# A change to a kernel

A Trainium2 kernel in raw Bass. Each change is traced through the code before it is run; then its result is given, and at the end why.

## The inputs

From the reference program:

~~~python
D_MODEL = 1024
BATCH = 1
SEQ = 1024
DEPTH = 2
GRID_W = 64
CTX_LEN = 256
NORM_EPS = 1e-6
ROPE_BASE = 10000.0
Q_BLOCK = 128
MLA_HEADS = 6
MLA_Q_RANK = 256
MLA_KV_RANK = 128
MLA_NOPE = 64
MLA_ROPE = 32
MLA_V = 64
MLA_WIDTH = MLA_HEADS * MLA_V
MLA_SCALE = (MLA_NOPE + MLA_ROPE) ** -0.5
SWA_HEADS = 6
SWA_KV_HEADS = 2
SWA_REP = SWA_HEADS // SWA_KV_HEADS
SWA_HEAD_DIM = 64
SWA_WINDOW = 128
SWA_WIDTH = SWA_HEADS * SWA_HEAD_DIM
SWA_SCALE = SWA_HEAD_DIM ** -0.5
CONV_CH = 256
CONV_K = 3
MIX_WIDTH = MLA_WIDTH + SWA_WIDTH + CONV_CH
IN_SPLITS = (MLA_Q_RANK, MLA_KV_RANK, MLA_ROPE, SWA_WIDTH, SWA_KV_HEADS * SWA_HEAD_DIM, SWA_KV_HEADS * SWA_HEAD_DIM, CONV_CH, CONV_CH, CONV_CH)
IN_WIDTH = sum(IN_SPLITS)
N_EXPERTS = 16
EXPERT_FF = 512
EC_CAPACITY_FACTOR = 2
N_MOD = 6
DEPTH_2 = 1
CHUNK = 64
PLE_DIM = 256
ROPE_THETA = 10000.0
GLA_HEADS = 4
GLA_WIDTH = D_MODEL // 2
GLA_DK = GLA_WIDTH // 2 // GLA_HEADS
GLA_DV = GLA_WIDTH // GLA_HEADS
GLA_GATE_RANK = 16
def setup_inputs(seed=0):
    out = dict(first_inputs(seed))
    for name, value in second_inputs(seed + 1).items():
        if name != "x":
            out[name + "_2"] = value
    return out
def setup_inputs(seed=0):
    import zlib
    import numpy as np
    out = dict(_drawn_inputs(seed))
    spreads = {}
    factors = {'norm1_g': 4.116,
     'mla_q_norm_g': 8.0,
     'mla_kv_norm_g': 8.0,
     'swa_sink': 8.0,
     'norm2_g': 4.761,
     'b_a_2': 2.957,
     'lam_q2_2': 8.0,
     'lam_k2_2': 8.0,
     'norm_ple_2': 3.056}
    for name, (base, spread) in spreads.items():
        noise = np.random.default_rng([zlib.crc32(name.encode()), seed]).standard_normal(out[name].shape)
        drawn = base * np.exp(spread * noise) if base else spread * noise
        out[name] = __import__('jax').numpy.asarray(drawn.astype(out[name].dtype))
    for name, factor in factors.items():
        out[name] = (out[name] * factor).astype(out[name].dtype)
    return out
~~~

## The kernel

This version passes the check below. Parts that the changes do not touch are left out, as marked.

~~~python
from contextlib import ExitStack, contextmanager
import math
import numpy as np
import concourse.bass as bass
from concourse import mybir
F32 = mybir.dt.float32
F32R = mybir.dt.float32r
BF16 = mybir.dt.bfloat16
U32 = mybir.dt.uint32
I32 = mybir.dt.int32
ALU = mybir.AluOpType
ACT = mybir.ActivationFunctionType
AX = mybir.AxisListType
P = 128
D = 1024
KD = D // P
# ... lines 17 to 22 left out
NE, FF = 16, 512
CAP_L, CAP_C = 2 * NLAT // NE, 2 * NCTX // NE
SLOTS = CAP_L + CAP_C
# ... lines 26 to 33 left out
HT0 = XT0 + KD * NTS
# ... lines 35 to 38 left out
SEL0 = ARENA - 160
def sl(i, n=1):
    return bass.ds(i, n)
# ... lines 42 to 45 left out
        self.eng, self.sem, self.n, self.base = eng, sem, 0, 0
# ... lines 47 to 55 left out
        self.rows = dram("rows", NT, D)
        self.shares = dram("shares", EARLY_SHARES, P, NLAT)
        self.moe = [dram(f"moe{l}", NT, D) for l in range(LAYERS)]
        self.arena_at, self.tensors = (nc.sbuf_base + 31) // 32 * 32, {}
        ctx.enter_context(nc.sbuf_tensor("arena", [P, ARENA], F32))
        self.psum = ctx.enter_context(nc.psum_tensor("psum", [P, 8 * 512], F32))
        self.bank = [self.psum[:, 512 * b:512 * (b + 1)] for b in range(8)]
        self.pools = [[ctx.enter_context(nc.semaphore(f"stage{k}_{i}")) for i in range(48)] for k in range(2)]
        self.swdge = [[ctx.enter_context(nc.semaphore(f"rows{l}_{i}")) for i in range(11)] for l in range(LAYERS)]
# ... lines 65 to 67 left out
        self.ident = const("ident", [P, P])
# ... lines 69 to 84 left out
        for r0, r1 in ((XT0, HT0), (HT0, PR0), (PR0, ARENA)):
# ... lines 86 to 104 left out
    def part(self, off, *shape):
        return self.at(off, *shape, dt=F32R)
    def keep_busy(self, pe, n, bank=7):
        for _ in range(n):
            pe.matmul(self.bank[bank][:, 0:3 * P], self.bmask[:, 2 * P:3 * P], self.bmask[:, 0:3 * P],
                      start=True, stop=True, skip_group_check=True)
    @contextmanager
    def stage(self):
        nc = self.nc
        mine, before = self.pools[self.turn % 2], self.pools[(self.turn + 1) % 2]
        left = list(mine)
        with nc.Block(no_gpsimd_drain=True) as block:
            if self.turn:
                @block.gpsimd
                def _(pool):
                    pool.sem_clear(range(before[0].num, before[-1].num + 1))
            yield block, (lambda n=1: left.pop(0) if n == 1 else [left.pop(0) for _ in range(n)])
        self.turn += 1
# ... lines 123 to 129 left out
    ring = k.at(wring, 2, KT * wide)
# ... lines 131 to 137 left out
        def _(sp):
            if before:
                before(sp, pre)
            def body(i, first, js=(0, 1)):
                for j in js:
                    if not first:
                        sp.wait_ge(full[j * C + C - 1], i)
                    sp.dma_start(ring[:, j, :], w_tile(2 * i + j)).then_inc(loaded[j], 16)
            halves(sp, M, body)
# ... lines 147 to 179 left out
            def _(act):
                drain(act, "act")
        if "dve" in engines:
            @block.vector
            def _(dve):
                drain(dve, "dve")
# ... lines 186 to 191 left out
def pick(T, m, t0, n, rows=slice(0, P)):
# ... lines 193 to 195 left out
def tile_of(W, m):
    if isinstance(m, int):
        return W[m]
    return W[sl(m)].rearrange("a p n -> p (a n)")
class Modulation:
    GROUPS, G = 12, 4
    def __init__(self, k, l, sem, ring, rows, banks, columns, groups, slots=4):
        self.k, self.l, self.range, self.slots = k, l, groups, slots
        self.ring, self.rows = k.at(ring, slots, KD * 512), k.at(rows, 2, 512)
        self.banks, self.columns = banks, columns
        self.loaded, self.made, self.taken, self.turned, self.own = sem(slots), sem(), sem(), sem(), sem()
# ... lines 207 to 214 left out
        for kt in range(KD):
# ... lines 216 to 237 left out
        at = l * 6 * KD
# ... lines 239 to 249 left out
        self.m, self.first, self.n = m, first, len(m.range)
# ... lines 251 to 271 left out
        def _(sp):
            sp.dma_start(x[:, :], a["cond"]).then_inc(ld2, 16)
            sp.dma_start(k.ident[:, :], a["ident"]).then_inc(ld, 16)
            sp.dma_start(k.vec[:, :], a["vec"]).then_inc(ld, 16)
            sp.dma_start(k.bmask[:, :], a["band_mask"]).then_inc(ld, 16)
            for g in range(6):
                m.load_one(sp, g)
            sp.dma_start(k.at(XN0, KD, NT), a["x"]).then_inc(xin, 16)
            sp.wait_ge(xin, 16)
        @block.tensor
        def _(pe):
            pe.wait_ge(cond_set, 2)
            pe.wait_ge(ld, 48)
            for g in range(6):
                m.multiply_one(pe, g)
                if g:
                    m.turn_one(pe, g - 1)
            m.turn_one(pe, 5)
        @block.scalar
        def _(act):
            act.wait_ge(ld2, 16)
            act.activation(e[:, :], x[:, :], ACT.Exp, scale=-1.0).then_inc(ex, 1)
            for g in range(6):
                m.take_one(act, g)
# ... lines 296 to 319 left out
    def __init__(self, k, sem, src, dst, KT, chunks, gain, shift, at_, width=D, each=False, parts=None,
                 parked=None, banks=range(8)):
        self.k, self.src, self.dst, self.gain, self.shift, self.width = k, src, dst, gain, shift, width
# ... lines 323 to 332 left out
        sq, rs, src, dst, work, upto = self.sq, self.rs, self.src, self.dst, self.work, self.upto
# ... lines 334 to 353 left out
        for c, (t0, n, kts) in enumerate(work):
# ... lines 355 to 360 left out
        for c, (t0, n, kts) in enumerate(self.work if self.parts else []):
# ... lines 362 to 381 left out
        k, rs, src, dst = self.k, self.rs, self.src, self.dst
        link = Links(dve, self.own)
        for c, (t0, n, kts) in enumerate(self.work):
# ... lines 385 to 408 left out
        self.src, self.KT, self.chunks, self.parts = src, KT, chunks, parts
# ... lines 410 to 432 left out
def norm(k, src, dst, KT, chunks, gain, shift, at_=FREE0, width=D, each=False):
# ... lines 434 to 440 left out
    def __init__(self, k, sem, src, chunks, gain, parts, ring, r, banks, first=None, width=D, slots=8, place=lambda c, kt: KD * c + kt + 1):
        self.RING, self.place = slots, place
        self.k, self.src, self.chunks, self.gain, self.parts, self.width = k, src, chunks, gain, parts, width
        self.sq, self.r, self.banks = k.at(ring, self.RING, 512), r, banks
        self.first = first
# ... lines 446 to 449 left out
        for kt in kts:
# ... lines 451 to 453 left out
        for kt in kts:
# ... lines 455 to 485 left out
        bank = lambda w: self.k.bank[self.banks[self.sums_of * c + w]][:, 0:n]
# ... lines 487 to 513 left out
    raw, lo, hi = k.at(wring, 2, D), k.part(wring, 2, D), k.part(whi, 2, D)
    with k.stage() as (block, sem):
        loaded, full, free = sem(2), sem(4), sem(4)
        w_hi, w_lo, sent = sem(), sem(), sem()
        S = scaled(sem)
# ... lines 519 to 521 left out
        def _(sp):
            for n in range(M):
                if n >= 2:
                    sp.wait_ge(full[2 * (n % 2) + 1], n // 2)
                sp.dma_start(raw[:, n % 2, :], w_tile(n)).then_inc(loaded[n % 2], 16)
                if sync_work:
                    sync_work(sp, n, S, sent)
# ... lines 529 to 553 left out
        def _(pool):
            S.pool(pool)
# ... lines 556 to 611 left out
    raw, lo = k.at(wring, 2, W), k.part(wring, 2, W)
    hi = k.part(wring + 2 * W if whi is None else whi, 2, W)
    with k.stage() as (block, sem):
        loaded, full, free = sem(2), sem(2 * C), sem(2 * C)
        w_hi, w_lo, pre = sem(), sem(), sem()
# ... lines 617 to 622 left out
        def _(sp):
            for n in range(M):
                j = n % 2
                if n >= 2:
                    sp.wait_ge(full[j * C + C - 1], n // 2)
                sp.dma_start(raw[:, j, :], w_tile(n)).then_inc(loaded[j], 16)
                if n == 1:
                    if before:
                        before(sp, pre)
                if extra and n:
                    extra.sync(sp, n)
# ... lines 634 to 672 left out
        def _(act):
            def split(n):
                act.wait_ge(loaded[n % 2], 16 * (n // 2) + 16)
                if n >= 2:
                    act.wait_ge(full[n % 2 * C + C - 1], n // 2)
                act.activation(hi[:, n % 2, :], raw[:, n % 2, :], ACT.Copy).then_inc(w_hi, 1)
            drain(act, "act", split)
        @block.vector
        def _(dve):
            def split(n):
                dve.wait_ge(w_hi, n + 1)
                dve.tensor_tensor(lo[:, n % 2, :], raw[:, n % 2, :], hi[:, n % 2, :].bitcast(F32), ALU.subtract).then_inc(w_lo, 1)
            drain(dve, "dve", split)
            if extra:
                extra.m.finish(dve)
# ... lines 688 to 698 left out
    turned = [SK, SQ, SQ + 1, SQ + 2]
# ... lines 700 to 702 left out
        ld, swapped, used, tfull, own, z, y = [sem() for _ in range(7)]
        @block.sync
        def _(sp):
            for dst, src in ((cos, "swa_cos"), (sin, "swa_sin"), (mcos, "mla_cos"), (msin, "mla_sin"), (swap, "swap32")):
                sp.dma_start(dst, k.a[src]).then_inc(ld, 16)
# ... lines 708 to 720 left out
        def _(act):
            for g in range(3):
                act.wait_ge(tfull, g + 1)
                n = min(4, NT // P - 4 * g)
                act.activation(SV[:, 8 * g:8 * g + 2 * n, 0:64], k.bank[g][:, 0:n * P].rearrange("p (a b) -> p a b", b=64), ACT.Copy)
        @block.gpsimd
        def _(pool):
            pool.memset(SV[:, :, 64:P], 1.0)
            for f in range(2):
                t0 = seq[0][0]
                pool.tensor_tensor(PR[:, CC + f, t0:NT], PR[:, CC + f, t0:NT], PR[:, CU + f, t0:NT], ALU.mult).then_inc(z, 1)
            for f in range(2):
                pool.wait_ge(y, f + 1)
                t0 = seq[0][0]
                pool.tensor_tensor(MIX[:, 6 + f, t0:NT], PR[:, CU + f, t0:NT], PR[:, CB + f, t0:NT], ALU.mult)
# ... lines 736 to 787 left out
    half = lambda g: slice(64 * g, 64 * g + 64)
    sums = lambda n: k.bank[6 + n % 2][:, 0:H * WIDE].rearrange("p (h c) -> p h c", c=WIDE)
    with k.stage() as (block, sem):
        k_hi, k_lo, q_hi, q_lo, s_full, nb_set, p_set, sk_set, own = [sem() for _ in range(9)]
        t_full, pt_a, pt_b, pv_done, args_set, o_out, blank, backed, placed = [sem() for _ in range(9)]
# ... lines 793 to 823 left out
            def turned(u):
                pe.wait_ge(p_set, u + 1)
                if u:
                    pe.wait_ge(pt_a, u)
                    pe.wait_ge(pt_b, second(u)) if second(u) else None
                for t in range(tiles(u)):
                    mm = pe.transpose(k.bank[4 + t // 4][:, (t % 4) * P:(t % 4 + 1) * P], pr[:, u % 2, t * P:(t + 1) * P], k.ident[:, :])
                    if t == min(4, tiles(u)) - 1 or t == 4:
                        mm.then_inc(t_full, 1)
# ... lines 833 to 864 left out
        def _(pool):
            for g in range(2):
                pool.memset(klo[half(1 - g), g, :].bitcast(F32), 0.0).then_inc(blank, 1)
# ... lines 868 to 989 left out
        k_in, q_in, v_in, tab_in, full, turned, ones_set, ready = [sem() for _ in range(8)]
        out = {"act": sem(), "dve": sem()}
        @block.sync
        def _(sp):
            sp.dma_start(wk, k.a["w_uk"][l].rearrange("m p n -> p m n")).then_inc(k_in, 16)
            sp.dma_start(wq, k.a["w_uq"][l].rearrange("m p (k n) -> p m k n", k=2)).then_inc(q_in, 16)
            sp.dma_start(table, k.a["kr_table"]).then_inc(tab_in, 16)
            sp.dma_start(wv, k.a["w_uv"][l]).then_inc(v_in, 16)
# ... lines 998 to 1054 left out
        def _(pool):
            pool.memset(V[:, :, 64:P], 1.0).then_inc(ones_set, 1)
            pool.wait_ge(ones_set, 1)
            for y, x in enumerate(rotated):
                kind, m, t0, n = items[x]
                pool.wait_ge(turned, y + 1)
                pool.wait_ge(out["dve"], upto("dve", x))
                pool.tensor_tensor(QT[64:96, m, t0:t0 + n], QT[64:96, m, t0:t0 + n], tmp[64:96, y % 3, :], ALU.add).then_inc(ready, 1)
def latent_attention(k, l, with_ctx):
    QT, KT, V, MIX = k.at(XT0, 6, NT), k.at(KT0, 6, NT), k.at(V0, NT // P * 6, P), k.at(HT0, KD, NT)
    H, R, LAG, ROW = 6, 4, 2, MLA_ROW
# ... lines 1066 to 1085 left out
    S_BANK, C_BANK, O_BANK, M_BANK = (0, 1, 2), (3, 4), (5, 6), 7
# ... lines 1087 to 1094 left out
        lo, hi, last = upto[mine[0]], upto[mine[-1] + 1], units[u][3] - 2
        cut = lambda x: lo + min(hi - lo, -(-(hi - lo) * min(x, last) // last))
# ... lines 1097 to 1102 left out
        c_full, p_set, d_done, rec_set, o_out, own = [sem() for _ in range(6)]
# ... lines 1104 to 1262 left out
def residual(k, M, KT, chunks, w_tile, rhs, gate, before=None, wring=FREE0, make=None, put=None, beside=None):
# ... lines 1264 to 1274 left out
def token_parts(k, hi, lo, stride=NT, t1=0):
# ... lines 1276 to 1288 left out
def project_in(k, l, with_ctx):
    X, PR, MIX = k.at(XN0, KD, NT), k.at(PR0, 15, NT), k.at(HT0, KD, NT)
# ... lines 1291 to 1306 left out
    M = len(order)
# ... lines 1308 to 1311 left out
    first = 0 if with_ctx else NCTX
    q_parts = [(0, NCTX), (NCTX, 512), (NCTX + 512, 512)] if with_ctx else [(NCTX, 512), (NCTX + 512, 512)]
    at = {m: n for n, m in enumerate(order)}
    KV_SUMS, TURN, Q_SUMS = 3, 5, 6
    last = 3 * ((M - 1) % 2) + 2
    acc = k.moe[l] if with_ctx else k.moe[l][NCTX:NT, :]
    shifts = k.mods[:, l * 6 * KD:l * 6 * KD + KD, :]
    with k.stage() as (block, sem):
        loaded, full, free, w_hi, w_lo = sem(2), sem(6), sem(6), sem(), sem()
# ... lines 1321 to 1323 left out
        turned, own_sv, z, y = sem(), sem(), sem(), sem()
        zeroed, cleared = k.swdge[l][6], sem()
        S = Scaled(k, sem, lambda kt, t0, n: X[:, kt, t0:t0 + n], ALL, gain, parts, PR0, r, (6, 7, 6), slots=16,
                   place=lambda c, kt: 2 * kt + c + 1 if c < 2 else 2 * KD + kt + 1)
# ... lines 1328 to 1596 left out
    with_ctx = l < LAYERS - 1
# ... lines 1598 to 1603 left out
def selected(k):
    s = k.at(SEL0, 8, NE)
    return s[:, 0, :].bitcast(U32), s[:, 1, :].bitcast(U32), s[:, 2, :], s[:, 3, :]
def route(k, l, with_ctx):
# ... lines 1608 to 1617 left out
    rows = [k.at(p, D) for p in (o + wide_o + 4 * D, o + wide_o + 5 * D, o + 3600)]
# ... lines 1619 to 1621 left out
    rl, rc, al, ac = selected(k)
# ... lines 1623 to 1629 left out
    SUM, AFF, BACK, LISTS = 3, 2, 2, (4, 5, 3)
# ... lines 1631 to 1637 left out
    with k.stage() as (block, sem):
# ... lines 1639 to 1641 left out
        sub, ex, aff, afft, top, back, own, late, turned = [sem() for _ in range(9)]
# ... lines 1643 to 1660 left out
                    sp.dma_start(to[:, 0:4096], tile_of(k.a["w_gate"], l * NE + j)).then_inc(w_gu, 16)
                    sp.dma_start(to[:, 4096:8192], tile_of(k.a["w_up"], l * NE + j)).then_inc(w_gu, 16)
                    sp.dma_start(to[:, 8192:12288], tile_of(k.a["w_down"], l * NE + j)).then_inc(w_d, 16)
# ... lines 1664 to 1841 left out
        def _(pool):
            for m, t in enumerate(tiles):
                w = 1 if t < CT else 0
                if m == 0:
                    pool.wait_ge(sh_out, 2 * len(sets))
                pool.wait_ge(row_out, 2 * m + 2)
                pool.tensor_tensor(rows[m % 3], rows[m % 3], SH[:, w, :], ALU.add).then_inc(added, 1)
        @block.vector
        def _(dve):
# ... lines 1851 to 1872 left out
            sums = k.bank[SUM][:, 32 * t_first:32 * NT // P].rearrange("p (t e) -> p t e", e=32)
            dve.tensor_scalar(r.rearrange("p (t a) -> p t a", a=1), sums[:, :, NE:NE + 1], 1.0 / D, EPS, ALU.mult, ALU.add).then_inc(meaned, 1)
# ... lines 1875 to 1883 left out
            dve.tensor_tensor(s, s, wide(st[:, 0, 0:n]), ALU.subtract).then_inc(sub, 1)
# ... lines 1885 to 1893 left out
            for c0 in range(0, CAP_L, 8):
# ... lines 1895 to 1897 left out
                link(dve.max_index(idx[rows_, c0:c0 + 8].bitcast(U32), v8, w))
                if c0 + 8 < CAP_L:
                    link(dve.match_replace(w, v8, w, -1.0))
            if with_ctx:
                link(dve.tensor_copy(idxf[ctx_rows, 0:CAP_C], idx[ctx_rows, 0:CAP_C].bitcast(U32)))
            dve.tensor_copy(idxf[0:32 + NE, :], idx[0:32 + NE, :].bitcast(U32)).then_inc(top, 1)
            dve.wait_ge(turned, 1)
            front, back_, b0 = k.bank[LISTS[0]], k.bank[LISTS[1]], k.bank[BACK]
            dve.tensor_copy(later, back_[:, 0:2 * NE]).then_inc(late, 1)
            if with_ctx:
                dve.tensor_copy(rc[0:CAP_C, :], k.bank[LISTS[2]][0:CAP_C, 0:NE])
                dve.tensor_copy(ac[0:CAP_C, :], k.bank[LISTS[2]][0:CAP_C, NE:2 * NE])
            dve.wait_ge(back, 1)
            link(dve.tensor_copy(al, b0[:, NE:2 * NE]))
            link(dve.tensor_scalar(best[:, 0, :], b0[:, 0:NE], float(W2), None, ALU.add))
            link(dve.tensor_tensor(best[:, 1, :], front[:, NE:2 * NE], al, ALU.is_ge))
            link(dve.tensor_tensor(al, front[:, NE:2 * NE], al, ALU.max))
            link(dve.tensor_tensor(best[:, 2, :], front[:, 0:NE], best[:, 0, :], ALU.subtract))
            link(dve.tensor_tensor(best[:, 2, :], best[:, 2, :], best[:, 1, :], ALU.mult))
            link(dve.tensor_tensor(best[:, 2, :], best[:, 2, :], best[:, 0, :], ALU.add))
# ... lines 1918 to 1924 stand in the diff
    side = (0, 1) if with_ctx else (1, 0)
    xg, xc = k.at(o, 2, D), k.at(o + 2 * D, 2, D)
    xgT = k.at(o + 4 * D, 2, KD, SLOTS)
    hid = k.at(o + 4 * D + 2 * KD * SLOTS, 2, 4, SLOTS)
    o2 = o + 4 * D + 2 * KD * SLOTS + 8 * SLOTS
    sg, ys, yc = k.at(o2, 2, SLOTS), k.at(o2 + 2 * SLOTS, 2, D), k.at(o2 + 2 * SLOTS + 2 * D, 2, D)
    aslot = k.at(SEL0 + 5 * NE, 2)
    slots = k.at(SEL0 + 4 * NE, 6)
    rl, rc, al, ac = selected(k)
    N2 = NE // 2
    per = 512 // W
    groups = [(g, min(per, KD - g)) for g in range(0, KD, per)]
    GA, GV = [g for g in range(len(groups)) if g % 2 == 0], [g for g in range(len(groups)) if g % 2]
    acc = k.moe[l]
    YF = 3 if with_ctx else 2
    yt = k.at(o2 + 2 * SLOTS + 4 * D, D)
    assert o2 + 2 * SLOTS + 5 * D <= SEL0
    assert o2 + 2 * SLOTS + 6 * D <= SEL0
    thirds = not with_ctx
    raw_hid, hid_hi, hid_lo = k.at(o + 2 * D, 2, SLOTS), k.part(o + 2 * D + 2 * SLOTS, 4, SLOTS), k.part(o + 2 * D + 6 * SLOTS, 4, SLOTS)
    down_hi, down_lo = k.part(o2 + 2 * SLOTS + 2 * D, 4 * D), k.part(HT0, 2, 12 * 1024)[:, :, 8192:12288]
    pieces = [slice(2 * D * m, 2 * D * m + 2 * D) for m in range(2)]
    lslot = [slots[:, j:j + 1].bitcast(U32) for j in range(2)]
    cslot = [slots[0:CAP_C, 2 + j:3 + j].bitcast(U32) for j in range(2)]
    lout, cout = slots[:, 4:5].bitcast(U32), slots[0:CAP_C, 5:6].bitcast(U32)
    def pairs(eng, body):
        body(0, True, False)
        with eng.Fori(1, N2 - 1) as i:
            body(i, False, False)
        body(N2 - 1, False, True)
    with k.stage() as (block, sem):
        idx_set, out_idx, aff_set, gate_set = [sem() for _ in range(4)]
        w_gu, w_d = k.swdge[l][7:9], k.swdge[l][9:11]
        gate = k.at(SEL0 + 5 * NE + 4, 9)
        g0, g1, gc0, gc1, s_done, sc_done = k.swdge[l][:6]
        g_in, gc_in = (g0, g1), (gc0, gc1)
        t_full, x_act, x_dve, gu_full, silu, hid_in, y_full, y_act, y_dve, yt_set = [sem() for _ in range(10)]
        gated, h_hi, d_hi, d_lo = [sem() for _ in range(4)]
        @block.sync
        def _(sp):
            def body(i, first, last):
                for j in range(2):
# ... lines 1967 to 1971 left out
                    sp.dma_start(ring[:, side[j], 0:4096], tile_of(k.a["w_gate"], l * NE + e)).then_inc(w_gu[j], 16)
                    sp.dma_start(ring[:, side[j], 4096:8192], tile_of(k.a["w_up"], l * NE + e)).then_inc(w_gu[j], 16)
                    if not first:
                        sp.wait_ge(y_full, YF * (e - 1))
                    sp.dma_start(ring[:, side[j], 8192:12288], tile_of(k.a["w_down"], l * NE + e)).then_inc(w_d[j], 16)
            pairs(sp, body)
        @block.gpsimd
        def _(pool):
            def hold(pool):
                held[0] = held[0] % 8 + 1
                pool.tensor_tensor(gate[:, held[0]:held[0] + 1], gate[:, 0:1], gate[:, 0:1], ALU.mult)
            held = [0]
            pool.memset(gate, 0.0).then_inc(gate_set, 1)
            pool.wait_ge(gate_set, 1)
            def gather(e, j, steady):
# ... lines 1987 to 2000 left out
            def body(i, first, last):
                for j in range(2):
# ... lines 2003 to 2012 left out
                    pool.indirect_dma_start(acc, bass.IndirectOffsetOnAxis(ap=lout, axis=0), ys[:, j, :], None,
                                            compute_op=ALU.add).then_inc(s_done, 16)
                    if with_ctx:
# ... lines 2016 to 2022 left out
                        pool.indirect_dma_start(acc, bass.IndirectOffsetOnAxis(ap=cout, axis=0), yc[0:CAP_C, j, :], None,
                                                compute_op=ALU.add).then_inc(sc_done, 16)
# ... lines 2025 to 2029 left out
        def _(pe):
# ... lines 2031 to 2053 left out
            def body(i, first, last):
                for j in range(2):
# ... lines 2056 to 2074 left out
                    def down(bank, c0, c1, half):
                        for kt in range(4):
                            w0 = 8192 + kt * D + half * 512
                            if thirds:
                                w, to = slice(kt * D + half * 512, kt * D + half * 512 + 512), k.bank[bank][0:CAP_L, :]
# ... lines 2080 to 2086 left out
                    old = not (first and j == 0)
                    if with_ctx:
                        if old:
                            pe.wait_ge(y_dve, 2 * e)
                        for kt in range(4):
                            for half in range(2):
                                w0, r0 = 8192 + kt * D + half * 512, 64 * half + 32 * (kt % 2)
# ... lines 2094 to 2108 left out
        def _(act):
# ... lines 2110 to 2113 left out
            def body(i, first, last):
                for j in range(2):
# ... lines 2116 to 2133 left out
                    act.activation(aslot[:, j:j + 1], al[:, sl(e)], ACT.Copy).then_inc(aff_set, 1)
                    act.wait_ge(aff_set, e + 1)
                    if not first:
                        act.wait_ge(s_done, 16 * (e - 1))
                    for h in range(2):
                        act.wait_ge(y_full, YF * e + h + (2 if with_ctx else 1))
                        act.activation(ys[:, j, 512 * h:512 * h + 512], k.bank[5 + h][:, :], ACT.Copy,
                                       scale=aslot[:, j:j + 1]).then_inc(y_act, 1)
            pairs(act, body)
        @block.vector
        def _(dve):
            def low_part(e, m):
                dve.wait_ge(h_hi, 4 * e + m + 1)
                dve.tensor_tensor(hid_lo[:, m, 0:W], raw_hid[:, m % 2, 0:W], hid_hi[:, m, 0:W].bitcast(F32), ALU.subtract).then_inc(hid_in, 1)
            take_x(dve, 0, 0, GV, x_dve)
            def body(i, first, last):
                for j in range(2):
                    e = 2 * i + j
                    for m in range(4):
                        dve.wait_ge(silu, 4 * e + m + 1)
# ... lines 2154 to 2159 left out
                        dve.tensor_tensor(raw_hid[:, m % 2, 0:W], sg[:, m % 2, 0:W], k.bank[m % 2][:, W:2 * W],
                                          ALU.mult).then_inc(gated, 1)
                        if m:
                            low_part(e, m - 1)
                        if m in (1, 2):
                            dve.wait_ge(d_hi, 2 * e + m)
                            w = pieces[m - 1]
                            dve.tensor_tensor(down_lo[:, side[j], w], ring[:, side[j], 8192:12288][:, w], down_hi[:, w].bitcast(F32), ALU.subtract).then_inc(d_lo, 1)
                    if thirds:
                        low_part(e, 3)
                    if not (last and j == 1):
                        take_x(dve, e + 1, 1 - j, GV, x_dve)
                    if with_ctx:
                        if not first:
                            dve.wait_ge(sc_done, 16 * (e - 1))
                        dve.wait_ge(y_full, YF * e + 1)
                        for h in range(2):
                            cut, t = slice(512 * h, 512 * h + 512), yt[0:CAP_C, 512 * h:512 * h + 512]
                            dve.tensor_copy(t, k.bank[7][64 * h + 32:64 * h + 64, :]).then_inc(yt_set, 1)
                            dve.wait_ge(yt_set, 4 * e + 2 * h + 1)
                            dve.tensor_tensor(t, k.bank[7][64 * h:64 * h + 32, :], t, ALU.add).then_inc(yt_set, 1)
# ... lines 2181 to 2186 stand in the diff
    R = 8
    rows = k.at(PR0, R, D)
    tiles = list(range(0 if with_ctx else CT, TT))
    srcv = k.moe[l].rearrange("(t p) n -> t p n", p=P)
    with k.stage() as (block, sem):
        loaded, full, free = sem(R), sem(), sem()
        @block.sync
        def _(sp):
            for i, t in enumerate(tiles):
                if i >= R:
                    sp.wait_ge(full, 2 * (i - R) + 2)
                sp.dma_start(rows[:, i % R, :], srcv[t]).then_inc(loaded[i % R], 16)
        @block.tensor
        def _(pe):
            k.keep_busy(pe, 9)
            for i in range(len(tiles)):
                pe.wait_ge(loaded[i % R], 16 * (i // R) + 16)
                for q in range(2):
# ... lines 2205 to 2207 left out
                    for f in range(4):
                        c0 = (4 * q + f) * P
                        mm = pe.transpose(k.bank[n % 8][:, f * P:(f + 1) * P], rows[:, i % R, c0:c0 + P], k.ident[:, :])
# ... lines 2211 to 2213 left out
            k.keep_busy(pe, 38, n % 8)
        @block.vector
        def _(dve):
            for i, t in enumerate(tiles):
                tok = t * P
                for q in range(2):
                    n = 2 * i + q
                    dve.wait_ge(full, n + 1)
                    for f in range(4):
                        m = 4 * q + f
                        to = XN[:, m, tok:tok + P] if with_ctx else XM[:, m, tok - NCTX:tok - NCTX + P]
                        ins = dve.scalar_tensor_tensor(to, k.bank[n % 8][:, f * P:(f + 1) * P], mod(k, l, 5, m, tok), XT[:, m, tok:tok + P],
                                                       ALU.mult, ALU.add)
                    ins.then_inc(free, 1)
def second_half(k, l, gain):
# ... lines 2229 to 2235 stand in the diff
LT = NLAT // P
DH, DSCALE = 4, 64 ** -0.5
LAM_INIT = 0.8 - 0.6 * math.exp(0.0)
FFT = 22
GQ, GK, GA, GG, DQ, DK, GV, DV = 0, 2, 4, 5, 9, 13, 17, 21
NPROJ = 25
END2 = PR0 + NPROJ * NLAT
XM0 = PR0 + 17 * NLAT
XF0 = PR0 + 14 * NLAT
def latent(v):
    return v[:, :, NCTX:NT]
def halves_of(k, hi, lo):
    h, l = k.part(hi, KD, NLAT), k.part(lo, KD, NLAT)
# ... lines 2249 to 2252 left out
def project2(k):
    X, PR = k.at(XM0, KD, NLAT), k.at(PR0, NPROJ, NLAT)
    col = lambda name, kt: k.vec[:, k.v[name] + kt:k.v[name] + kt + 1]
    both = k.gain[:, 0:KD, 0]
# ... lines 2257 to 2271 left out
    with k.stage() as (block, sem):
        @block.vector
        def _(dve):
            dve.tensor_tensor(both, k.vec[:, k.v["final_g"]:k.v["final_g"] + KD], k.vec[:, k.v["norm_mix"]:k.v["norm_mix"] + KD], ALU.mult)
# ... lines 2276 to 2280 left out
    def evict(dve, n, c, bank, S, free, sent):
# ... lines 2282 to 2284 left out
        if order[n] == GG and c == 0:
            dve.wait_ge(made["turned"], 8)
# ... lines 2287 to 2317 left out
            dve.tensor_tensor(x, x, tmp, ALU.add).then_inc(made["turned"], 1)
# ... lines 2319 to 2336 left out
        for kt in RES.get(n, ()):
# ... lines 2338 to 2383 left out
def linear_attention(k):
    PR, MIX = k.at(PR0, NPROJ, NLAT), k.at(HT0, KD, NT)
# ... lines 2386 to 2388 left out
    S, gate = k.at(PR0 + GV * NLAT, 2, NCH, P), PR[:, GG:GG + GH, :]
# ... lines 2390 to 2395 left out
    last = lambda f: k.blast[:, f * NCH:(f + 1) * NCH].rearrange("p (m a) -> p m a", a=1)
# ... lines 2397 to 2401 left out
        sq, meaned, rooted, scaled, turned, put = [sem() for _ in range(6)]
        @block.sync
        def _(sp):
            sp.dma_start(keepf, k.a["fwd_keep"]).then_inc(ld, 16)
            sp.dma_start(keepb, k.a["bwd_keep"]).then_inc(ld, 16)
# ... lines 2407 to 2531 left out
        def _(pool):
            pool.memset(aT, 0.0).then_inc(zer, 1)
            for f in range(2):
                pool.wait_ge(qbs, f + 1)
                pool.tensor_tensor(kb[:, f, :], kb[:, f, :], kk[:, f, :], ALU.mult).then_inc(kbs, 1)
            for h in range(GH):
                pool.tensor_scalar(gate[:, h, :], gate[:, h, :], k.vec[:, k.v["gla_norm"] + h:k.v["gla_norm"] + h + 1], None,
                                   ALU.mult).then_inc(grown, 1)
# ... lines 2540 to 2630 left out
def differential_attention(k):
    PR, MIX = k.at(PR0, NPROJ, NLAT), k.at(HT0, KD, NT)
# ... lines 2633 to 2654 left out
        def _(sp):
            sp.dma_start(cmask, k.a["chunk_mask"]).then_inc(ld, 16)
# ... lines 2657 to 2786 left out
        def _(pool):
            def scale(h):
                pool.wait_ge(r_set, h + 1)
                for i in range(LT):
                    pool.tensor_scalar(O[:, h % 2, i, :], O[:, h % 2, i, :], rr[:, h, i:i + 1], None, ALU.mult).then_inc(even, 1)
            for h in range(DH):
                scale(h)
# ... lines 2794 to 2867 left out
def feed_up(k):
    X, H = k.at(XF0, KD, NLAT), k.at(PR0, FFT, NLAT)
# ... lines 2870 to 2989 left out
        def _(pool):
            S.pool(pool)
            for n in range(1, KD - 1):
                pool.wait_ge(squared, n + 1)
                if n > 1:
                    pool.wait_ge(gathered, n - 1)
                pool.tensor_tensor(total, sq[:, 0, :] if n == 1 else total, sq[:, n % 2, :], ALU.add).then_inc(gathered, 1)
# ... lines 2997 to 3095 left out
def feed_down(k, load_residual):
    XT, H = k.at(XT0, KD, NT), k.at(PR0, FFT, NLAT)
# ... lines 3098 to 3107 left out
        def _(sp):
            for s in range(S):
                if s >= RAW:
                    sp.wait_ge(used, s - RAW + 1)
                sp.dma_start(raw[:, s % RAW, :], k.a["w_down_2"][s // FFT, s % FFT]).then_inc(loaded[s % RAW], 16)
                if s == RAW + 4:
                    load_residual(sp, pre)
        @block.scalar
        def _(act):
            for s in range(S):
                if s >= SPLIT:
                    act.wait_ge(used, s - SPLIT + 1)
                act.wait_ge(loaded[s % RAW], 16 * (s // RAW) + 16)
                act.activation(whi[:, s % SPLIT, :], raw[:, s % RAW, :], ACT.Copy).then_inc(w_hi, 1)
                act.activation(xhi[:, s % SPLIT, :], H[:, s % FFT, :], ACT.Copy).then_inc(x_hi, 1)
# ... lines 3123 to 3166 left out
def second_block(k):
    XT, HT, PR, MIX = k.at(XT0, KD, NT), k.at(HT0, KD, NT), k.at(PR0, NPROJ, NLAT), k.at(HT0, KD, NT)
# ... lines 3169 to 3310 left out
~~~

## The check

Each version is built for the chip and then run in the instruction-level simulator with its race detector on. The run must end, and the outputs must be finite and agree with the reference within bounds. A version can fail by a data race, a semaphore race, a deadlock, NaN or inf, wrong values, a read of memory that it has not written, or a refusal by the build. The simulator fills memory that was never written with NaN and refuses most reads of bytes that still belong to an earlier tile.

## Change 1, to the kernel above

~~~diff
--- before.py
+++ after.py
@@ -1918,7 +1918,8 @@
             dve.tensor_scalar(rl, best[:, 2, :], float(NCTX), None, ALU.add)
             if m1:
                 m1.finish(dve)
-def experts(k, l, with_ctx):
+def experts(k, l):
+    with_ctx = False
     ring = k.at(HT0, 2, 12 * 1024)
     o = HT0 + 24 * 1024
     W = SLOTS if with_ctx else CAP_L
@@ -2181,6 +2182,305 @@
                             dve.wait_ge(yt_set, 4 * e + 2 * h + 2)
                             dve.tensor_scalar(yc[0:CAP_C, j, cut], t, ac[0:CAP_C, sl(e)], None, ALU.mult).then_inc(y_dve, 1)
             pairs(dve, body)
+def context_experts(k, l):
+    ring, low = k.at(HT0, 2, 12 * 1024), k.part(HT0, 2, 12 * 1024)
+    o = HT0 + 24 * 1024
+    xg, small = k.at(o, D), k.at(o + D, 2, D)
+    xc, yc = small[0:CAP_C, 0, :], small[0:CAP_C, 1, :]
+    sums = k.at(o + D, 4, 512)[64:64 + CAP_C, 0:2, :]
+    yt, hid_c = k.at(o + 3 * D, D)[0:CAP_C, :], k.at(o + 4 * D, 512)[0:CAP_C, :]
+    o1 = o + 4 * D + 512
+    xh, xl, xct = k.part(o1, KD, P), k.part(o1 + D, KD, P), k.at(o1 + 2 * D, KD, CAP_C)
+    o2 = o1 + 2 * D + KD * CAP_C
+    hid, hid_t, ys = k.at(o2, 512), k.at(o2 + 512, 4, SLOTS), k.at(o2 + 512 + 4 * SLOTS, 2, D)
+    high = k.part(o2 + 512 + 4 * SLOTS + 2 * D, 4, 2, FF)
+    assert o2 + 512 + 4 * SLOTS + 2 * D + 8 * FF <= SEL0
+    side = (0, 1)
+    aslot, slots = k.at(SEL0 + 5 * NE, 2), k.at(SEL0 + 4 * NE, 6)
+    rl, rc, al, ac = selected(k)
+    N2 = NE // 2
+    acc = k.moe[l]
+    lslot = [slots[:, j:j + 1].bitcast(U32) for j in range(2)]
+    cslot = [slots[0:CAP_C, 2 + j:3 + j].bitcast(U32) for j in range(2)]
+    lout, cout = slots[:, 4:5].bitcast(U32), slots[0:CAP_C, 5:6].bitcast(U32)
+    GU = 3
+    def raw_part(j, kt):
+        return ring[:, side[j], 0:8192].rearrange("p (u a) -> p u a", u=2)[:, :, kt * FF:(kt + 1) * FF]
+    def low_part(j, kt):
+        return low[:, side[j], 0:8192].rearrange("p (u a) -> p u a", u=2)[:, :, kt * FF:(kt + 1) * FF]
+    def pairs(eng, body):
+        body(0, True, False)
+        with eng.Fori(1, N2 - 1) as i:
+            body(i, False, False)
+        body(N2 - 1, False, True)
+    with k.stage() as (block, sem):
+        idx_set, out_idx, aff_set, gate_set = [sem() for _ in range(4)]
+        w_gu, w_d = k.swdge[l][7:9], k.swdge[l][9:11]
+        gate = k.at(SEL0 + 5 * NE + 4, 9)
+        g0, g1, gc0, gc1, s_done, sc_done = k.swdge[l][:6]
+        g_in, gc_in = (g0, g1), (gc0, gc1)
+        t_full, x_hi, x_lo, xc_out, w_hi, w_lo, used = [sem() for _ in range(7)]
+        c_full, c_out, c_sum, c_silu, c_gated, silu, gated = [sem() for _ in range(7)]
+        hc_full, hc_out, h_full, h_out = [sem() for _ in range(4)]
+        y_full, y_act, y_dve, yt_set = [sem() for _ in range(4)]
+        @block.sync
+        def _(sp):
+            def body(i, first, last):
+                for j in range(2):
+                    e = 2 * i + j
+                    if not first:
+                        sp.wait_ge(used, KD * (e - 1))
+                    sp.dma_start(ring[:, side[j], 0:4096], tile_of(k.a["w_gate"], l * NE + e)).then_inc(w_gu[j], 16)
+                    sp.dma_start(ring[:, side[j], 4096:8192], tile_of(k.a["w_up"], l * NE + e)).then_inc(w_gu[j], 16)
+                    if not first:
+                        sp.wait_ge(y_full, 3 * (e - 1))
+                    sp.dma_start(ring[:, side[j], 8192:12288], tile_of(k.a["w_down"], l * NE + e)).then_inc(w_d[j], 16)
+            pairs(sp, body)
+        @block.gpsimd
+        def _(pool):
+            def hold(pool):
+                held[0] = held[0] % 8 + 1
+                pool.tensor_tensor(gate[:, held[0]:held[0] + 1], gate[:, 0:1], gate[:, 0:1], ALU.mult)
+            held = [0]
+            pool.memset(gate, 0.0).then_inc(gate_set, 1)
+            pool.wait_ge(gate_set, 1)
+            def gather(e, j, steady):
+                if steady:
+                    pool.wait_ge(t_full, GU * e)
+                hold(pool)
+                pool.tensor_copy(lslot[j], rl[:, sl(e)]).then_inc(idx_set, 1)
+                pool.wait_ge(idx_set, 2 * e + 1)
+                hold(pool)
+                pool.indirect_dma_start(xg, None, k.rows, bass.IndirectOffsetOnAxis(ap=lslot[j], axis=0)).then_inc(g_in[j], 16)
+                hold(pool)
+                pool.tensor_copy(cslot[j], rc[0:CAP_C, sl(e)]).then_inc(idx_set, 1)
+                pool.wait_ge(idx_set, 2 * e + 2)
+                hold(pool)
+                pool.indirect_dma_start(xc, None, k.rows, bass.IndirectOffsetOnAxis(ap=cslot[j], axis=0)).then_inc(gc_in[j], 16)
+            gather(0, 0, False)
+            def body(i, first, last):
+                for j in range(2):
+                    e = 2 * i + j
+                    if not (last and j == 1):
+                        gather(e + 1, 1 - j, True)
+                    pool.wait_ge(y_act, 2 * (e + 1))
+                    if not (first and j == 0):
+                        pool.wait_ge(s_done, 16 * e)
+                    hold(pool)
+                    pool.tensor_copy(lout, rl[:, sl(e)]).then_inc(out_idx, 1)
+                    pool.wait_ge(out_idx, 2 * e + 1)
+                    hold(pool)
+                    pool.indirect_dma_start(acc, bass.IndirectOffsetOnAxis(ap=lout, axis=0), ys[:, j, :], None,
+                                            compute_op=ALU.add).then_inc(s_done, 16)
+                    pool.wait_ge(y_dve, 2 * (e + 1))
+                    if not (first and j == 0):
+                        pool.wait_ge(sc_done, 16 * e)
+                    hold(pool)
+                    pool.tensor_copy(cout, rc[0:CAP_C, sl(e)]).then_inc(out_idx, 1)
+                    pool.wait_ge(out_idx, 2 * e + 2)
+                    hold(pool)
+                    pool.indirect_dma_start(acc, bass.IndirectOffsetOnAxis(ap=cout, axis=0), yc, None,
+                                            compute_op=ALU.add).then_inc(sc_done, 16)
+            pairs(pool, body)
+            pool.wait_ge(s_done, 16 * NE)
+            pool.wait_ge(sc_done, 16 * NE)
+        @block.tensor
+        def _(pe):
+            k.keep_busy(pe, 70)
+            def turn_rows(i, j):
+                for g in range(2):
+                    for f in range(4):
+                        kt = 4 * g + f
+                        mm = pe.transpose(k.bank[2 + g][:, f * P:(f + 1) * P], xg[:, kt * P:(kt + 1) * P], k.ident[:, :])
+                    mm.then_inc(t_full, 1)
+                for kt in range(KD):
+                    mm = pe.transpose(k.bank[4][:, kt * CAP_C:(kt + 1) * CAP_C], xc[:, kt * P:(kt + 1) * P], k.ident[0:CAP_C, 0:CAP_C])
+                mm.then_inc(t_full, 1)
+            def latent(j, kt):
+                for u in range(2):
+                    to, hi, lo = k.bank[u][:, :], high[:, kt % 4, u, :], low_part(j, kt)[:, u, :]
+                    pe.matmul(to, xh[:, kt, :], hi, start=(kt == 0), stop=False)
+                    pe.matmul(to, xh[:, kt, :], lo, start=False, stop=False)
+                    mm = pe.matmul(to, xl[:, kt, :], hi, start=False, stop=(kt == KD - 1))
+                mm.then_inc(used, 1)
+            def context(e, i, j):
+                pe.wait_ge(xc_out, e + 1)
+                pe.wait_ge(w_gu[j], 32 * i + 32)
+                for kt in range(0, KD, 2):
+                    for u in range(2):
+                        for x in range(2):
+                            r0, w0 = 64 * u + 32 * x, 4096 * u + (kt + x) * FF
+                            mm = pe.matmul(k.bank[7][r0:r0 + CAP_C, :], xct[:, kt + x, :], ring[:, side[j], w0:w0 + FF],
+                                           start=(kt == 0), stop=(kt == KD - 2), skip_group_check=True)
+                mm.then_inc(c_full, 1)
+            pe.wait_ge(g_in[0], 16)
+            pe.wait_ge(gc_in[0], 16)
+            turn_rows(0, 0)
+            context(0, 0, 0)
+            def body(i, first, last):
+                for j in range(2):
+                    e = 2 * i + j
+                    old, more = not (first and j == 0), not (last and j == 1)
+                    pe.wait_ge(x_lo, 2 * (e + 1))
+                    if old:
+                        pe.wait_ge(yt_set, 4 * e)
+                    for kt in range(KD):
+                        pe.wait_ge(w_lo, KD * e + kt + 1)
+                        latent(j, kt)
+                    pe.wait_ge(c_gated, e + 1)
+                    if more:
+                        pe.wait_ge(g_in[1 - j], 16 * (i + j) + 16)
+                        pe.wait_ge(gc_in[1 - j], 16 * (i + j) + 16)
+                        turn_rows(i + j, 1 - j)
+                    for kt in range(4):
+                        mm = pe.transpose(k.bank[4][:, 256 + kt * CAP_C:256 + (kt + 1) * CAP_C], hid_c[:, kt * P:(kt + 1) * P],
+                                          k.ident[0:CAP_C, 0:CAP_C])
+                    mm.then_inc(hc_full, 1)
+                    pe.wait_ge(gated, e + 1)
+                    for kt in range(4):
+                        mm = pe.transpose(k.bank[0][:, kt * P:(kt + 1) * P], hid[:, kt * P:(kt + 1) * P], k.ident[:, :])
+                    mm.then_inc(h_full, 1)
+                    if more:
+                        context(e + 1, i + j, 1 - j)
+                    pe.wait_ge(w_d[j], 16 * i + 16)
+                    pe.wait_ge(hc_out, e + 1)
+                    for kt in range(4):
+                        for half in range(2):
+                            w0, r0 = 8192 + kt * D + half * 512, 64 * half + 32 * (kt % 2)
+                            mm = pe.matmul(k.bank[1][r0:r0 + CAP_C, :], hid_t[:, kt, CAP_L:SLOTS], ring[:, side[j], w0:w0 + 512],
+                                           start=(kt < 2), stop=(kt >= 2), skip_group_check=True)
+                    mm.then_inc(y_full, 1)
+                    pe.wait_ge(h_out, e + 1)
+                    if old:
+                        pe.wait_ge(y_act, 2 * e)
+                    for half in range(2):
+                        for kt in range(4):
+                            w0 = 8192 + kt * D + half * 512
+                            mm = pe.matmul(k.bank[5 + half][:, :], hid_t[:, kt, 0:CAP_L], ring[:, side[j], w0:w0 + 512],
+                                           start=(kt == 0), stop=(kt == 3))
+                        mm.then_inc(y_full, 1)
+            pairs(pe, body)
+            k.keep_busy(pe, 52, 0)
+        def turned(g):
+            return k.bank[2 + g][:, :].rearrange("p (a b) -> p a b", b=P), slice(4 * g, 4 * g + 4)
+        @block.scalar
+        def _(act):
+            def x_high(e, g):
+                act.wait_ge(t_full, GU * e + g + 1)
+                src, kts = turned(g)
+                act.activation(xh[:, kts, :], src, ACT.Copy).then_inc(x_hi, 1)
+            def w_high(e, i, j, kt, steady):
+                if kt == 0:
+                    act.wait_ge(w_gu[j], 32 * i + 32)
+                if steady:
+                    act.wait_ge(used, KD * e + kt - 3)
+                act.activation(high[:, kt % 4, :, :], raw_part(j, kt), ACT.Copy).then_inc(w_hi, 1)
+            def context_out(e):
+                act.wait_ge(c_full, e + 1)
+                for u in range(2):
+                    act.activation(sums[:, u, :], k.bank[7][64 * u + 32:64 * u + 64, :], ACT.Copy).then_inc(c_out, 1)
+            def context_silu(e):
+                act.wait_ge(c_sum, 2 * e + 1)
+                act.activation(sums[:, 0, :], sums[:, 0, :], ACT.Silu).then_inc(c_silu, 1)
+            for g in range(2):
+                x_high(0, g)
+            for kt in range(4):
+                w_high(0, 0, 0, kt, False)
+            context_out(0)
+            context_silu(0)
+            def body(i, first, last):
+                for j in range(2):
+                    e = 2 * i + j
+                    more = not (last and j == 1)
+                    for kt in range(4, KD):
+                        w_high(e, i, j, kt, True)
+                    act.wait_ge(used, KD * (e + 1))
+                    act.activation(hid, k.bank[0][:, :], ACT.Silu).then_inc(silu, 1)
+                    if more:
+                        for g in range(2):
+                            x_high(e + 1, g)
+                    act.wait_ge(h_full, e + 1)
+                    act.activation(hid_t[:, :, 0:CAP_L], k.bank[0][:, :].rearrange("p (a b) -> p a b", b=P), ACT.Copy).then_inc(h_out, 1)
+                    if more:
+                        for kt in range(4):
+                            w_high(e + 1, i + j, 1 - j, kt, True)
+                        context_out(e + 1)
+                        context_silu(e + 1)
+                    act.activation(aslot[:, j:j + 1], al[:, sl(e)], ACT.Copy).then_inc(aff_set, 1)
+                    act.wait_ge(aff_set, e + 1)
+                    if not first:
+                        act.wait_ge(s_done, 16 * (e - 1))
+                    for h in range(2):
+                        act.wait_ge(y_full, 3 * e + h + 2)
+                        act.activation(ys[:, j, 512 * h:512 * h + 512], k.bank[5 + h][:, :], ACT.Copy,
+                                       scale=aslot[:, j:j + 1]).then_inc(y_act, 1)
+            pairs(act, body)
+        @block.vector
+        def _(dve):
+            def context_in():
+                dve.tensor_copy(xct, k.bank[4][:, 0:KD * CAP_C].rearrange("p (a b) -> p a b", b=CAP_C)).then_inc(xc_out, 1)
+            def x_low(e, g):
+                dve.wait_ge(x_hi, 2 * e + g + 1)
+                src, kts = turned(g)
+                dve.tensor_tensor(xl[:, kts, :], src, xh[:, kts, :].bitcast(F32), ALU.subtract).then_inc(x_lo, 1)
+            def w_low(e, j, kt):
+                if kt == 0:
+                    dve.wait_ge(c_full, e + 1)
+                dve.wait_ge(w_hi, KD * e + kt + 1)
+                dve.tensor_tensor(low_part(j, kt), raw_part(j, kt), high[:, kt % 4, :, :].bitcast(F32), ALU.subtract).then_inc(w_lo, 1)
+            def context_sums(e):
+                for u in range(2):
+                    dve.wait_ge(c_out, 2 * e + u + 1)
+                    dve.tensor_tensor(sums[:, u, :], k.bank[7][64 * u:64 * u + 32, :], sums[:, u, :], ALU.add).then_inc(c_sum, 1)
+            def context_gated(e):
+                dve.wait_ge(c_sum, 2 * e + 2)
+                dve.wait_ge(c_silu, e + 1)
+                dve.tensor_tensor(hid_c, sums[:, 0, :], sums[:, 1, :], ALU.mult).then_inc(c_gated, 1)
+            dve.wait_ge(t_full, GU)
+            context_in()
+            for g in range(2):
+                x_low(0, g)
+            for kt in range(4):
+                w_low(0, 0, kt)
+            context_sums(0)
+            context_gated(0)
+            def body(i, first, last):
+                for j in range(2):
+                    e = 2 * i + j
+                    more = not (last and j == 1)
+                    for kt in range(4, KD):
+                        w_low(e, j, kt)
+                    dve.wait_ge(silu, e + 1)
+                    dve.tensor_tensor(hid, hid, k.bank[1][:, :], ALU.mult).then_inc(gated, 1)
+                    dve.wait_ge(hc_full, e + 1)
+                    if more:
+                        context_in()
+                    dve.tensor_copy(hid_t[:, :, CAP_L:SLOTS],
+                                    k.bank[4][:, 256:384].rearrange("p (a b) -> p a b", b=CAP_C)).then_inc(hc_out, 1)
+                    if more:
+                        for g in range(2):
+                            x_low(e + 1, g)
+                        for kt in range(2):
+                            w_low(e + 1, 1 - j, kt)
+                        context_sums(e + 1)
+                    dve.wait_ge(y_full, 3 * e + 1)
+                    for h in range(2):
+                        dve.tensor_copy(yt[:, 512 * h:512 * h + 512], k.bank[1][64 * h + 32:64 * h + 64, :]).then_inc(yt_set, 1)
+                    for h in range(2):
+                        t = yt[:, 512 * h:512 * h + 512]
+                        dve.wait_ge(yt_set, 4 * e + h + 1)
+                        dve.tensor_tensor(t, k.bank[1][64 * h:64 * h + 32, :], t, ALU.add).then_inc(yt_set, 1)
+                    if more:
+                        for kt in range(2, 4):
+                            w_low(e + 1, 1 - j, kt)
+                        context_gated(e + 1)
+                    if not (first and j == 0):
+                        dve.wait_ge(sc_done, 16 * e)
+                    for h in range(2):
+                        cut = slice(512 * h, 512 * h + 512)
+                        dve.wait_ge(yt_set, 4 * e + 3 + h)
+                        dve.tensor_scalar(yc[:, cut], yt[:, cut], ac[0:CAP_C, sl(e)], None, ALU.mult).then_inc(y_dve, 1)
+            pairs(dve, body)
 def combine(k, l, with_ctx):
     XT = k.at(XT0, KD, NT)
     XM, XN = k.at(XM0, KD, NLAT), k.at(XN0, KD, NT)
@@ -2229,7 +2529,10 @@
     with_ctx = l < LAYERS - 1
     XT, HT = k.at(XT0, KD, NT), k.at(HT0, KD, NT)
     route(k, l, with_ctx)
-    experts(k, l, with_ctx)
+    if with_ctx:
+        context_experts(k, l)
+    else:
+        experts(k, l)
     combine(k, l, with_ctx)
 GH, GC = 4, 64
 NCH = NLAT // GC
~~~

### Trace

1. Hunks in order.
- `experts(k, l)` fixes `with_ctx = False`.
- The new `context_experts` uses the ring at HT0, scratch from `o`, banks 0–7, 26 stage semaphores, and `k.swdge[l]` entries 0–5 and 7–10.
- `second_half` picks one function by `with_ctx`.

2. Constants and space. CAP_L is 128, CAP_C is 32 and SLOTS is 160.
- New scratch past `o` in columns: 4096 + 512 + 2048 + 256 + 512 + 640 + 2048 + 4096 = 14208.
- The old layout needed 4096 + 2560 + 1280 + 320 + 6144 = 14400 under `assert o2 + 2 * SLOTS + 6 * D <= SEL0`, so the new assert holds.
- The stage pool holds 48 semaphores, and 4+7+7+4+4 = 26 are taken.

3. Does `sums` overlap `xc` or `yc`? It starts at the same `o + D`, but the slice is `[64:64 + CAP_C, 0:2, :]`, partitions 64–95. `xc` and `yc` sit on partitions 0–31. The bytes are disjoint.

4. Operands. `dve.tensor_tensor(sums[:, u, :], k.bank[7][64 * u:64 * u + 32, :], sums[:, u, :], ...)` has one PSUM and one SBUF input, and all operands start on quadrant boundaries. `hid_c` multiplies two SBUF inputs that both start at partition 64. The Trainium skill's VectorE page allows only one PSUM tensor input and warns of SBUF inputs in different quadrants; neither is broken. The latent matmuls pair F32R with F32R, and the context ones F32 with F32.

5. Weight ring. Can a tile be reloaded too early? For e=2, SP waits `used` >= 8, all of expert 0's latents; at e=15 it is 112, experts 0–13. The down part waits `y_full` >= 3(e-1), which is 3 at e=2. `w_gu[j]` gains 32 per trip. `context(e + 1, i + j, 1 - j)` waits 32i+32 for e=2i+1 and 32(i+1)+32 for e=2i+2, matching.

6. Raw weights overwritten in place by their low parts. PE's `context` reads them raw, and `w_low` at kt=0 waits `c_full` >= e+1. ScalarE's read is closed by `w_hi` >= 8e+kt+1. PE reads each low part after `w_lo` >= 8e+kt+1. SP's `used` wait also follows these reads.

7. The four-slot `high`. At e=0, kt=4, ACT waits `used` >= 1, so slot 0 is free. At e=1, kt=0 it waits 5, which covers latent 4. The last, e=15, kt=7, waits 124, latent index 123. Each latent itself waited for the VectorE subtraction, so that reader is done too.

8. Gathers into single buffers `xg` and `xc`. `gather(1, 1, True)` waits `t_full` >= 3, after the third increment, which follows the `xc` transposes. In trip e, PE waits `g_in[1-j]` and `gc_in[1-j]` >= 16(i+j)+16: 16 on slot 1 for expert 1, 32 on slot 0 for expert 2. Index slots have had their earlier gather finish before reuse.

9. Banks 2 and 3. ScalarE reads after `t_full` >= 3e+g+1, and VectorE after `x_hi`. PE rewrites them after `x_lo` >= 2(e+1). `xh` is rewritten after ACT's `used` >= 8(e+1), and `xl` after the new `x_hi`, so no old latent still reads either.

10. Bank 4 has two column ranges. Could VectorE read one while PE writes the other? `context_in` for e+1 runs after `hc_full` >= e+1, the last PE write there in that trip. Before the next write PE has passed `hc_out`. The opening read is closed by `xc_out` >= 1 inside `context(0, 0, 0)`. `xct` is rewritten after `hc_full`, later on PE than `context(e)`.

11. Bank 7. ACT reads quadrant 1, then 3; VectorE waits `c_out` and reads quadrant 0, then 2. ACT on quadrant 3 may overlap VectorE on quadrant 0. The Trainium skill's PSUM page states that different quadrants of one bank run clean, including two reads. PE's next `context` follows its wait on `c_gated` >= e+1, after all four reads. Each quadrant has its own `start` at kt=0, so no group clears another's bits.

12. Banks 0 and 1.
- ACT reads bank 0 after `used` >= 8(e+1), and `gated` covers that read and VectorE's bank 1 read before PE reuses either.
- ACT's copy is closed by `h_out`, waited before trip e ends.
- Bank 1 then takes the context down product; the next latent waits `yt_set` >= 4e.
- At e=1 that is 4: two copies and two adds. The adds wait 4e+1 and 4e+2, the final multiplies 4e+3 and 4e+4, so the counts match.

13. `hid`, `hid_t`, `hid_c`. ACT's next silu follows `h_full`. Each half of `hid_t` is rewritten after a transpose later on PE than the old down matmuls. `context_gated(e + 1)` follows VectorE's `hc_full`. `sums` is rewritten only after a `context` that waited on `c_gated`.

14. Output. `ys[:, j]` waits `s_done` >= 16(e-1), the scatter two experts back. Single `yc` waits `sc_done` >= 16e. Pool waits `y_act` and `y_dve` >= 2(e+1), and the previous scatter before rewriting `lout` or `cout`. It drains both at 16*NE. Banks 5 and 6 wait `y_act` >= 2e.

15. Deadlock? Opening: PE turns rows and waits `xc_out`; VectorE gives it after `t_full` 3. `c_full` then frees VectorE's `w_low` and ACT's `context_out`. ACT waits `c_sum` 1, which VectorE gives after four `w_low`, whose `w_hi` are already issued.
Trip e: VectorE does `gated`, `context_in`, `x_low`, two `w_low`, `context_sums`. PE needs only `gated` and `xc_out` before `context(e+1)`; ACT's four `w_high` need `used` at most 8(e+1), already met. Then `y_full` 3e+1 needs `hc_out`, issued earlier. Pool gathers e+1 before waiting on `y_act`. No cycle appears, and the last trip skips every e+1 part consistently.

16. Preloads. `route` holds `sp.dma_start(to[:, 0:4096], ...).then_inc(w_gu, 16)`, whose condition is left out, as are the lines of old `experts` that may skip a load. `context_experts` loads every expert. If `route` preloaded in the context layer, `w_gu` counts would run ahead. The printed `side = (0, 1) if with_ctx else (1, 0)` hints at a layer-dependent preload but does not settle it.

17. Weighing. Every printed hand-over closes. The riskiest new access is the low part written over raw weights, closed by `dve.wait_ge(c_full, e + 1)` and `w_hi`; the unseen preload condition is the main doubt. The forecast is a pass.

Verdict before the run: it passes the check (chance of passing: 80 in 100).

### Result

The version passed the check.

## Why change 1 passed

A near version failed with a data race:

~~~text
PsumBankConflict: PSUM bank conflict (core 0): DVE READ(psum) and the earlier PE WRITE(psum) both use PSUM bank 4, partitions 0-31, and nothing orders them: the earlier instruction is PE instruction #4134 and engine DVE is only synchronized with PE instructions through #4130.
Prior Instruction I-9325 :  PE Matmult out=[dt.float32@psum_set+2400:[[4096, 128], [1, 32]]] in=[dt.float32@ident_set:[[128, 32], [1, 32]], dt.float32@words20544_2_66_set+18784:[[29456, 32], [1, 128]]] start_tensor_calc=True stop_tensor_calc=True is_transpose=True tile_size=(32, 128) tile_position=(0, 0)  update:S[stage1_18]++1
[cut]
~~~

From that version to this one:

~~~diff
--- before.py
+++ after.py
@@ -2418,6 +2418,5 @@
         @block.vector
         def _(dve):
-            def context_in(e):
-                dve.wait_ge(t_full, GU * (e + 1))
+            def context_in():
                 dve.tensor_copy(xct, k.bank[4][:, 0:KD * CAP_C].rearrange("p (a b) -> p a b", b=CAP_C)).then_inc(xc_out, 1)
             def x_low(e, g):
@@ -2438,5 +2437,6 @@
                 dve.wait_ge(c_silu, e + 1)
                 dve.tensor_tensor(hid_c, sums[:, 0, :], sums[:, 1, :], ALU.mult).then_inc(c_gated, 1)
-            context_in(0)
+            dve.wait_ge(t_full, GU)
+            context_in()
             for g in range(2):
                 x_low(0, g)
@@ -2453,7 +2453,7 @@
                     dve.wait_ge(silu, e + 1)
                     dve.tensor_tensor(hid, hid, k.bank[1][:, :], ALU.mult).then_inc(gated, 1)
+                    dve.wait_ge(hc_full, e + 1)
                     if more:
-                        context_in(e + 1)
-                    dve.wait_ge(hc_full, e + 1)
+                        context_in()
                     dve.tensor_copy(hid_t[:, :, CAP_L:SLOTS],
                                     k.bank[4][:, 256:384].rearrange("p (a b) -> p a b", b=CAP_C)).then_inc(hc_out, 1)
~~~

The easiest place to break is bank 4, which carries two column ranges. `turn_rows` fills columns 0–255, and the `hid_c` transposes fill 256–383. Without a wait for PE's writes to the second range, VectorE's `context_in` could read the first while PE is still writing the second. `dve.wait_ge(hc_full, e + 1)` now stands before that read, and PE's last bank 4 write of the trip carries that increment. PE's next writes there come in the following trip, after `pe.wait_ge(hc_out, e + 1)`, and `hc_out` follows `context_in` on VectorE. The opening read waits `t_full` 3, and `context(0, 0, 0)` waits `xc_out` 1 before PE writes the bank again.

The near version let `context_in(e)` wait only `t_full >= GU * (e + 1)`. Its message names bank 4, partitions 0–31, PE #4134 against synchronization through #4130: four instructions, matching the four `hid_c` transposes. Offset 2400 is 2048 + 352, column 256 + 3·32 of bank 4, and `stage1_18` is `hc_full` when the `sem()` calls are counted from zero. The VectorE instruction is not printed, but VectorE reads bank 4 only in `context_in` and in the `hid_t` copy, and that copy already stood behind `hc_full`; the read is therefore `context_in` behind the old `t_full` wait.

The deciding rule, in the message and on the Trainium skill's PSUM page, is per bank and quadrant: disjoint columns still collide. Harm from the near version on a chip: not run.

The trace in hindsight. The forecast was right. Step 10 decided it, naming `hc_full`, `hc_out` and the opening `xc_out`; step 17 ranked the in-place low parts as riskier, though the near fault lay in bank 4. Step 15 is false in "PE needs only `gated` and `xc_out`": before `context(e + 1)` in that trip PE also waits `c_gated`, and `g_in` and `gc_in` for the next expert, and inside it `w_gu`; none of these closes a cycle. Step 4 names the wrong page for one rule: the limit of one PSUM tensor input stands on the PSUM page, and the VectorE page holds the quadrant warning; the operands keep both. The other counts hold on recount: 14208 against 14400, 26 semaphores, 112, 124, 32. Step 16 rested on left-out `route` lines; the pass settles that doubt for the checked run.

To carry over. When two column ranges of one PSUM bank pass between engines, check that the reader waits for the writer's last write to any column of that bank and quadrant, not just to the columns read, or that the writes it does not wait for themselves wait for the read, as PE's do on `xc_out` at the opening.
